# A change to a kernel

A Trainium2 kernel in Tile for eight cores. Each change is traced through the code before it is run; then its result is given, and at the end why.

## The inputs

From the reference program:

~~~python
D_MODEL = 1024
BATCH = 1
SEQ = 256
DEPTH = 2
DEC_BATCH = 1
DEC_SEQ = 256
PAST_LEN = 128
HA = 8
D_NOPE = 64
D_ROPE = 32
D_V = 64
D_CQ = 384
D_C = 256
ROPE_BASE = 10000.0
QB = 128
MLA_SCALE = (D_NOPE + D_ROPE) ** -0.5
HB = 8
KVB = 2
GQ = HB // KVB
HD = 64
WINDOW = 128
WB = 128
WIN_SCALE = HD ** -0.5
NUM_BUCKETS = 32
MAX_DIST = 128
N_GROUPS = 4
EPG = 8
N_EXPERTS = N_GROUPS * EPG
TOP_K = 2
D_EXPERT = 256
MOE_BLK = 256
SPLITS = [D_CQ, D_CQ + D_C, D_CQ + D_C + D_ROPE,
          D_CQ + D_C + D_ROPE + HB * HD,
          D_CQ + D_C + D_ROPE + HB * HD + KVB * HD,
          D_CQ + D_C + D_ROPE + HB * HD + 2 * KVB * HD,
          D_CQ + D_C + D_ROPE + HB * HD + 2 * KVB * HD + D_MODEL]
N_IN = SPLITS[-1] + D_MODEL
EPS = 1e-6
NEG = -1e30
kernel_name = 'hybrid_mla_wingqa_hiermoe_encoder'
_drawn_inputs = setup_float32
def setup_float32(seed: int = 0) -> dict:
    key = jax.random.key(0)
    ks = jax.random.split(key, 24)
    L, D, F, E = DEPTH, D_MODEL, D_EXPERT, N_EXPERTS
    def nrm(k, shape, scale):
        return jax.random.normal(k, shape, jnp.float32) * scale
    return {
        'x_prompt': nrm(ks[0], (BATCH, SEQ, D), 1.0),
        'x_sample': nrm(ks[1], (DEC_BATCH, DEC_SEQ, D), 1.0),
        'rel_bias': nrm(ks[2], (NUM_BUCKETS, HB), 0.5),
        'ln_mix': 1.0 + nrm(ks[3], (L, D), 0.02),
        'w_in': nrm(ks[4], (L, D, N_IN), D ** -0.5),
        'ln_cq': 1.0 + nrm(ks[5], (L, D_CQ), 0.02),
        'ln_ckv': 1.0 + nrm(ks[6], (L, D_C), 0.02),
        'w_uq': nrm(ks[7], (L, D_CQ, HA * (D_NOPE + D_ROPE)), D_CQ ** -0.5),
        'w_ukv': nrm(ks[8], (L, D_C, HA * (D_NOPE + D_V)), D_C ** -0.5),
        'w_oa': nrm(ks[9], (L, HA * D_V, D), (HA * D_V) ** -0.5),
        'sink': nrm(ks[10], (L, HB), 0.5),
        'w_ob': nrm(ks[11], (L, HB * HD, D), (HB * HD) ** -0.5),
        'w_out': nrm(ks[12], (L, D, D), D ** -0.5),
        'ln_ffn': 1.0 + nrm(ks[13], (L, D), 0.02),
        'w_gr': nrm(ks[14], (L, D, N_GROUPS), D ** -0.5),
        'b_gr': nrm(ks[15], (L, N_GROUPS), 0.01),
        'w_er': nrm(ks[16], (L, D, E), D ** -0.5),
        'b_er': nrm(ks[17], (L, E), 0.01),
        'w_gate': nrm(ks[18], (L, E, D, F), D ** -0.5),
        'w_up': nrm(ks[19], (L, E, D, F), D ** -0.5),
        'w_down': nrm(ks[20], (L, E, F, D), F ** -0.5),
        'ln_final': 1.0 + nrm(ks[21], (D,), 0.02),
    }
def setup_float32(seed=0):
    import zlib
    import numpy as np
    out = dict(_drawn_inputs(seed))
    spreads = {}
    factors = {'ln_mix': 3.139,
     'ln_cq': 4.628,
     'sink': 41.064,
     'b_gr': 11.657,
     'ln_final': 20.648,
     'b_er': 3.184}
    for name, (base, spread) in spreads.items():
        noise = np.random.default_rng([zlib.crc32(name.encode()), seed]).standard_normal(out[name].shape)
        drawn = base * np.exp(spread * noise) if base else spread * noise
        out[name] = __import__('jax').numpy.asarray(drawn.astype(out[name].dtype))
    for name, factor in factors.items():
        out[name] = (out[name] * factor).astype(out[name].dtype)
    return out
def setup_inputs():
    return {k: jnp.asarray(v).astype(jnp.bfloat16) for k, v in setup_float32(0).items()}
~~~

## The kernel

This version passes the check below. Parts that the changes do not touch are left out, as marked.

~~~python
import math
import numpy as np
import ml_dtypes
import concourse.bass as bass
import concourse.tile as tile
from concourse import mybir
from concourse.kernels.custom_comms.mesh import tile_mesh_allgather_device, tile_mesh_alltoall_device
BF = mybir.dt.bfloat16
HF = mybir.dt.float16
F32 = mybir.dt.float32
I32 = mybir.dt.int32
ALU = mybir.AluOpType
ACTF = mybir.ActivationFunctionType
AX = mybir.AxisListType
CORES = [list(range(8))]
ALLAX = ("core_a", "core_b", "hbm")
L = 2
EPS = 1e-6
MLA_SCALE = 96 ** -0.5
SLOT = 64
WIN = 4
BIG = 1024.0
NEG = -1e30
C_CQ, C_CKV, C_KR, C_QB, C_KB, C_VB, C_GA, C_GB = 0, 384, 640, 672, 1184, 1312, 1440, 2464
def input_shard_spec():
    return {
        "x_prompt": (None, ("core_b", "hbm"), None),
        "x_sample": (None, ("core_b", "hbm"), None),
        "w_gate": (None, ALLAX, None, None),
        "w_up": (None, ALLAX, None, None),
        "w_down": (None, ALLAX, None, None),
    }
def bc(ap, axis, n):
    shp = list(ap.shape)
    shp[axis] = n
    return ap.broadcast_to(shp)
def _bucket(rel):
    n = np.abs(rel)
    nf = np.maximum(n, 1).astype(np.float32)
    v = np.log(nf / np.float32(8)) / np.float32(math.log(16.0)) * np.float32(8)
    large = np.minimum(8 + v.astype(np.int32), 15)
    return np.where(rel > 0, 16, 0) + np.where(n < 8, n, large)
def _tables():
# ... lines 44 to 51 left out
    cs = np.zeros((4, 32, 2, 64), np.float32)
# ... lines 53 to 69 left out
    cst[:, 384:448] = np.arange(64)[None] - BIG
    return oh, cs.reshape(128, 128), sel.reshape(128, 128), cst
def kernel(tc, ins, outs):
    nc = tc.nc
    PE, V, S, G, SY = nc.tensor, nc.vector, nc.scalar, nc.gpsimd, nc.sync
    oh_np, cs_np, sel_np, cst_np = _tables()
    bf = ml_dtypes.bfloat16
    oh_d = nc.inline_tensor(oh_np.astype(bf), name="c_oh")
    cs_d = nc.inline_tensor(cs_np, name="c_cs")
    sel_d = nc.inline_tensor(sel_np.astype(bf), name="c_sel")
    cst_d = nc.inline_tensor(np.ascontiguousarray(cst_np[:, :384]).astype(np.float16), name="c_cst")
    iota_d = nc.inline_tensor(np.ascontiguousarray(cst_np[:, 384:448]).astype(np.float16), name="c_iota")
    bias_d = nc.dram_tensor("bias_scratch", [8, 320], BF)
    pid = nc.partition_id()
    pb = pid % 4
    ps4 = pid // 4
    from contextlib import ExitStack
    with ExitStack() as es:
# ... lines 88 to 92 left out
        fp_pool = es.enter_context(tc.psum_pool(name="psf", bufs=1))
        es.enter_context(tc.manual_schedule(engines={mybir.EngineType.PE, mybir.EngineType.Activation, mybir.EngineType.DVE}))
        inflight = []
        win_now = [WIN]
        SYNC = mybir.DependencyInfo(mybir.DependencyClass.Sync, mybir.DependencyReason.DATA)
        holds = {}
        def wload(out, in_, hold=None):
            d = SY.dma_start(out=out, in_=in_)
            if hold in holds:
                tc.add_manual_dep(d.ins, holds.pop(hold).name, SYNC, reason="exchange first")
            w = win_now[0]
            if len(inflight) >= w:
                tc.add_manual_dep(d.ins, inflight[-w].name, SYNC, reason="load window")
            inflight.append(d.ins)
        def bank(shape, dt=F32, name="bank"):
            return pp.tile(shape, dt, name=name, tag="bank")
        xa = ap.tile([64, 2, 1024], BF, name="xa", tag="t4", bufs=5)
        SY.dma_start(out=xa[:, 0, :], in_=ins["x_prompt"][0])
        SY.dma_start(out=xa[:, 1, :], in_=ins["x_sample"][0])
        rb = cpool.tile([33, 8], BF, name="rb")
        V.memset(rb[32:33, :], 1.0)
        oht = cpool.tile([33, 320], BF, name="oht")
        cst = cpool.tile([128, 384], HF, name="cst")
        S.dma_start(out=cst[:], in_=cst_d[:, :])
        sel = cpool.tile([64, 2, 64], BF, name="sel")
        S.dma_start(out=sel[:], in_=sel_d[bass.ds(ps4 * 64, 64), :].rearrange("p (a b) -> p a b", a=2))
        gv = cpool.tile([64, 128], BF, name="gv")
        V.memset(gv[:], 0.0)
        S.dma_start(out=gv[0:16, :], in_=ins["ln_mix"].rearrange("l (k p) -> (l k) p", p=128))
        G.dma_start(out=gv[16:22, :], in_=ins["ln_cq"].rearrange("l (k p) -> (l k) p", p=128))
        G.dma_start(out=gv[22:26, :], in_=ins["ln_ckv"].rearrange("l (k p) -> (l k) p", p=128))
        gv2 = cpool.tile([64, 128], BF, name="gv2")
        V.memset(gv2[:], 0.0)
        ones = cpool.tile([128, 128], BF, name="ones")
        V.memset(ones[:], 1.0)
        one32 = cpool.tile([128, 128], F32, name="one32")
        V.memset(one32[:], 1.0)
        mhalf = cpool.tile([128, 1], F32, name="mhalf")
        V.memset(mhalf[:], -0.5)
        warm = cpool.tile([128, 512], BF, name="warm")
        V.memset(warm[:], 0.0)
        wps = fp_pool.tile([128, 512], F32, name="wps")
        def fill(n):
            for _ in range(n):
                PE.matmul(wps[:], lhsT=warm[:, 0:128], rhs=warm[:], start=True, stop=True)
        cstb = cpool.tile([128, 128], BF, name="cstb")
        V.tensor_copy(cstb[:], cst[:, 0:128])
        identb = cstb[:]
        id32 = cpool.tile([128, 128], F32, name="id32")
        V.tensor_copy(id32[:], cst[:, 0:128])
        flipb = cpool.tile([128, 128], BF, name="flipb")
# ... lines 144 to 146 left out
        gain = cpool.tile([128, 2, 64], F32, name="gain")
        bias = cpool.tile([128, 4, 256], BF, name="bias")
        sink8 = cpool.tile([128, 2, 4], F32, name="sink8")
        browb = cpool.tile([128, 2, 36], F32, name="browb")
        fill(12)
        x = ap.tile([128, 8, 64], F32, name="x", tag="x", bufs=2)
        xps = bank([128, 8, 64])
        for k in range(8):
            for m in range(2):
                PE.matmul(xps[:, k, :], lhsT=xa[:, m, k * 128:(k + 1) * 128], rhs=sel[:, m, :], start=(m == 0), stop=(m == 1))
        gps = bank([128, 64], BF)
        PE.transpose(gps[:], gv[:], identb[0:64, 0:64])
        V.tensor_copy(gain[:, 0, :], gps[:])
        bsb = cpool.tile([8, 320], BF, name="bsb")
        def gained(src, K, g0, g1=0):
            xg = ap.tile([128, K, 64], F32, name="xg", tag="t2", bufs=3)
            V.tensor_tensor(xg[:], src, bc(gain[:, g1, g0:g0 + K].rearrange("p (k o) -> p k o", o=1), 2, 64), ALU.mult)
            return xg
        def mean_sq(terms, nfeat, M=64):
            ss = bank([M, 1])
            for i in range(M // 64):
                mmsum(ss[64 * i:64 * i + 64, :], [(t, one32[:, 0:1]) for t in terms])
            nt = ap.tile([M, 4], F32, name="nt", tag="nt", bufs=4)
            return ss, nt
        def diag(y, y2=None):
            dg = ap.tile([64, 64], F32, name="dg", tag="dg", bufs=2)
            if y2 is None:
                V.tensor_scalar(dg[:], id32[0:64, 0:64], y, None, ALU.mult)
            else:
                V.tensor_scalar(dg[:], id32[0:64, 0:64], y, y2, ALU.mult, ALU.mult)
            return dg
        def spread(dg):
            rs_ = bank([128, 1, 64])
            PE.matmul(rs_[:, 0, :], lhsT=one32[0:64, :], rhs=dg[:], start=True, stop=True)
            return rs_
        def mmsum(out, terms, first=True, last=True):
            for n, (a, b) in enumerate(terms):
                PE.matmul(out, lhsT=a, rhs=b, start=(first and n == 0), stop=(last and n == len(terms) - 1))
        keep = {}
        def load_mixer(l):
            win_now[0] = 4 if l == 0 else 3
            win = ins["w_in"][l].rearrange("(k p) n -> p k n", p=128)
            wz = wpool.tile([128, 8, 1440], BF, name="wz")
            for a, b, n in ((C_CKV, C_QB, 2), (C_KB, C_GA, 2), (0, C_CKV, 2), (C_QB, C_KB, 4)):
                for i in range(n):
                    c = slice(8 // n * i, 8 // n * (i + 1))
                    wload(out=wz[:, c, a:b], in_=win[:, c, a:b])
                if l == 0 and a == C_KB:
                    cs = keep["cs"] = cpool.tile([128, 2, 64], F32, name="cs")
                    SY.dma_start(out=cs[96:128], in_=cs_d[bass.ds(pb * 32, 32), :].rearrange("p (a b) -> p a b", a=2))
                    SY.dma_start(out=cs[64:96], in_=cs_d[bass.ds(pb * 32, 32), :].rearrange("p (a b) -> p a b", a=2))
                    SY.dma_start(out=oht[:], in_=oh_d[:, bass.ds(192 - pb * 64, 320)])
                    SY.dma_start(out=rb[0:32, :], in_=ins["rel_bias"][:, :])
            wuq = wpool.tile([128, 3, 8, 128], BF, name="wuq")
            for i in range(3):
                wload(out=wuq[:, i, :, 0:96], in_=ins["w_uq"][l][128 * i:128 * i + 128, :].rearrange("p (h c) -> p h c", c=96), hold="rows")
            wukv = wpool.tile([128, 2, 1024], BF, name="wukv")
            for i in range(2):
                wload(out=wukv[:, i], in_=ins["w_ukv"][l][128 * i:128 * i + 128, :])
            if l == 0:
                sink = keep["sink"] = cpool.tile([128, 2, 4], BF, name="sink")
                for i in range(2):
                    SY.dma_start(
                        out=sink[64 * i:64 * i + 64],
                        in_=bc(ins["sink"][:, 4 * i:4 * i + 4].rearrange("(o l) h -> o l h", o=1), 0, 64),
                    )
            woa = wpool.tile([128, 4, 1024], BF, name="woa")
            wob = wpool.tile([128, 4, 1024], BF, name="wob")
            wout = wpool.tile([128, 8, 1024], BF, name="wout")
            wkr = wpool.tile([128, 8, 64], BF, name="wkr")
            wukT = wpool.tile([64, 2, 8, 128], BF, name="wukT")
            wgs = [mpool.tile([128, 6144], BF, name="wm") for _ in range(3)]
            wgv = [w[:].rearrange("p (k n) -> p k n", n=2048) for w in wgs]
            def load_gate(m):
                for k in range(8):
                    wload(out=wgv[k // 3][:, k % 3, 1024 * m:1024 * m + 1024], in_=win[:, k, C_GA + 1024 * m:C_GA + 1024 * m + 1024], hold="gate")
            def load_ob():
                for i in range(2):
                    wobv = ins["w_ob"][l][256 * i:256 * i + 256, :].rearrange("(j p) n -> p j n", p=64)
                    for j in range(2):
                        wload(out=wob[64 * i:64 * i + 64, 2 * j:2 * j + 2], in_=wobv[:, 2 * j:2 * j + 2])
            def load_oa():
                for i in range(4):
                    wload(out=woa[:, i], in_=ins["w_oa"][l][128 * i:128 * i + 128, :])
                for i in range(8):
                    wload(out=wout[:, i], in_=ins["w_out"][l][128 * i:128 * i + 128, :])
            if l == 0:
                load_gate(0)
                load_ob()
                load_gate(1)
                load_oa()
            else:
                load_ob()
                load_oa()
# ... lines 241 to 243 left out
            if l == 0:
                SY.dma_start(out=gv2[0:16, :], in_=ins["ln_ffn"].rearrange("l (k p) -> (l k) p", p=128))
                SY.dma_start(out=gv2[16:24, :], in_=ins["ln_final"].rearrange("(k p) -> k p", p=128))
                iota = keep["iota"] = cpool.tile([128, 64], HF, name="iota")
                SY.dma_start(out=iota[:], in_=iota_d[:, :])
                brow = keep["brow"] = cpool.tile([1, 2, 36], BF, name="brow")
                wr = keep["wr"] = cpool.tile([128, 2, 8, 36], BF, name="wr")
                for lz in range(L):
                    SY.dma_start(out=brow[:, lz, 0:4], in_=ins["b_gr"][lz:lz + 1, :])
                    SY.dma_start(out=brow[:, lz, 4:36], in_=ins["b_er"][lz:lz + 1, :])
                    SY.dma_start(out=wr[:, lz, :, 0:4], in_=ins["w_gr"][lz].rearrange("(k p) e -> p k e", p=128))
                    SY.dma_start(out=wr[:, lz, :, 4:36], in_=ins["w_er"][lz].rearrange("(k p) e -> p k e", p=128))
            return wz, wkr, wuq, wukv, wukT, woa, wob, wout, wgv
        def load_experts(l):
            ew = []
            for e in range(4):
                wme = mpool.tile([128, 6144], BF, name="wm")
                wgu = wme[:, 0:4096].rearrange("p (k n) -> p k n", k=8)
                wdn = wme[:, 4096:6144].rearrange("p (k n) -> p k n", k=2)
                for i in range(2):
                    c = slice(4 * i, 4 * i + 4)
                    wload(out=wgu[:, c, 0:256], in_=ins["w_gate"][l, e].rearrange("(k p) n -> p k n", p=128)[:, c])
                    wload(out=wgu[:, c, 256:512], in_=ins["w_up"][l, e].rearrange("(k p) n -> p k n", p=128)[:, c])
                for i in range(2):
                    wload(out=wdn[:, i], in_=ins["w_down"][l, e][128 * i:128 * i + 128, :])
                ew.append((wgu, wdn))
            return ew
        def prepare(l):
            wz, wkr, wuq, wukv, wukT = wts[:5]
            V.tensor_copy(wkr[:, :, 0:32], wz[:, :, C_KR:C_KR + 32])
            V.tensor_copy(wkr[:, :, 32:48], wz[:, :, C_KR + 16:C_KR + 32])
            V.tensor_copy(wkr[:, :, 48:64], wz[:, :, C_KR:C_KR + 16])
        def prepare_heads(l):
            wz, wkr, wuq, wukv, wukT = wts[:5]
            for kt in range(3):
                V.tensor_copy(wuq[:, kt, :, 96:112], wuq[:, kt, :, 80:96])
                V.tensor_copy(wuq[:, kt, :, 112:128], wuq[:, kt, :, 64:80])
            for kt in range(2):
                tp = bank([64, 8, 128], BF)
                for hh in range(8):
                    PE.transpose(tp[:, hh, :], wukv[:, kt, 128 * hh:128 * hh + 64], identb)
                S.copy(wukT[:, kt], tp[:])
        wts = load_mixer(0)
        cs, sink, iota, brow, wr = (keep[n] for n in ("cs", "sink", "iota", "brow", "wr"))
        ew = load_experts(0)
        xs = xps
        for l in range(L):
            wz, wkr, wuq, wukv, wukT, woa, wob, wout, wgv = wts
            full = l == 0
            parts = range(2 if full else 1)
            KB, VB, CK, KR = (0, 1, 4, 8) if full else (0, 1, 2, 4)
            NS = 9 if full else 5
            AD = F32 if full else HF
            hg = ap.tile([128, 8, 64], F32, name="xg", tag="t2", bufs=3)
            sq = ap.tile([128, 8, 64], F32, name="sq", tag="t2", bufs=3)
            sr = ap.tile([128, 2, 64], F32, name="sr", tag="sr")
            h = ap.tile([128, 8, 64], HF, name="h", tag="h", bufs=1)
            halves = (slice(0, 4), slice(4, 8))
            for n, c in enumerate(halves):
                S.activation(sq[:, c], xs[:, c], ACTF.Square)
                V.tensor_tensor(hg[:, c], xs[:, c], bc(gain[:, 0, 8 * l + c.start:8 * l + c.stop].rearrange("p (k o) -> p k o", o=1), 2, 64), ALU.mult)
                S.copy(h[:, c], hg[:, c])
            for n, c in enumerate(halves):
                V.tensor_reduce(sr[:, n, :], sq[:, c].rearrange("p k t -> p t k"), AX.X, ALU.add)
            hs = [h]
            if full:
                hl = ap.tile([128, 8, 64], HF, name="hl", tag="hl")
                for c in halves:
                    V.tensor_tensor(hl[:, c], hg[:, c], h[:, c], ALU.subtract)
                hs.append(hl)
            if l == 0:
                S.copy(x[:], xs[:])
                prepare(0)
            def split(dst, src, p=slice(0, 128)):
                if full:
                    S.copy(dst[0], src)
                    V.tensor_tensor(dst[1], src, dst[0], ALU.subtract)
                else:
                    S.copy(dst[0], src)
            def zmm(out, w):
                mmsum(out, [(w(k), hx[:, k, :]) for hx in hs for k in range(8)])
            kvs = ap.tile([128, NS, 64], HF, name="kvs", tag="kvs")
            V.memset(kvs[:, KR, :], 0.0)
            ckv = bank([128, 2, 64])
            for hx in hs:
                for c in halves:
                    for j in range(2):
                        for k in range(c.start, c.stop):
                            PE.matmul(ckv[:, j, :], lhsT=wz[:, k, C_CKV + 128 * j:C_CKV + 128 * j + 128], rhs=hx[:, k, :], start=(hx is h and j == 0 and k == 0), stop=(hx is hs[-1] and j == 1 and k == 7))
            ss, nt0 = mean_sq([sr[:, 0, :], sr[:, 1, :]], 1024)
            V.tensor_scalar(nt0[:, 0:1], ss[:], 1.0 / 1024, EPS, ALU.mult, ALU.add)
            r0 = nt0[:, 1:2]
            G.tensor_tensor(r0, nt0[:, 0:1], mhalf[0:64, :], ALU.pow)
            sqk = ap.tile([128, 2, 64], F32, name="sqk", tag="sqk")
            S.activation(sqk[:], ckv[:], ACTF.Square)
            ckg = ap.tile([128, 2, 64], F32, name="ckg", tag="ckg")
# ... lines 340 to 348 left out
            rbc = ap.tile([128, 1, 64], F32, name="rbc", tag="rbc")
            V.tensor_copy(rbc[:], rp[:])
            csr = ap.tile([128, 2, 64], F32, name="csr", tag="csr")
            V.tensor_tensor(csr[64:128], cs[64:128], bc(rbc[64:128], 1, 2), ALU.mult)
            krt = ap.tile([96, 2, 64], F32, name="krt", tag="krt")
            V.tensor_tensor(krt[64:96, 0, :], kr[64:96], csr[64:96, 0, :], ALU.mult)
            V.tensor_tensor(krt[64:96, 1, :], kr[96:128], csr[96:128, 1, :], ALU.mult)
            if full:
                V.tensor_tensor(krt[64:96, 0, :], krt[64:96, 0, :], krt[64:96, 1, :], ALU.add)
                V.tensor_copy(kvs[64:96, KR, :], krt[64:96, 0, :])
                V.tensor_tensor(kvs[96:128, KR, :], krt[64:96, 0, :], kvs[64:96, KR, :], ALU.subtract)
            else:
                V.tensor_tensor(kvs[64:96, KR, :], krt[64:96, 0, :], krt[64:96, 1, :], ALU.add)
            kvb = bank([128, 2, 64])
            zmm(kvb[:, 0, :], lambda k: wz[:, k, C_KB:C_KB + 128])
            zmm(kvb[:, 1, :], lambda k: wz[:, k, C_VB:C_VB + 128])
            dgk = diag(ntk[:, 1:2], r0)
            kbz = ap.tile([128, 2, 64], F32, name="kbz", tag="kbz")
            V.tensor_tensor(kbz[:] if full else kvs[:, 0:2, :], kvb[:], bc(rbc[:], 1, 2), ALU.mult)
            if full:
                split((kvs[:, 0:2, :], kvs[:, 2:4, :]), kbz[:])
            rk = spread(dgk)
            ckf = ap.tile([128, 2, 64], F32, name="ckf", tag="ckf")
            V.tensor_tensor(ckf[:] if full else kvs[:, CK:CK + 2, :], ckg[:], bc(rk[:], 1, 2), ALU.mult)
            if full:
                split((kvs[:, CK:CK + 2, :], kvs[:, CK + 2:CK + 4, :]), ckf[:])
            kvall = ap.tile([128, 8, 64 * NS], HF, name="kvall", tag="s8", bufs=1)
            tile_mesh_allgather_device(tc, kvall[:], kvs[:].rearrange("p k t -> p (k t)"), "R p f -> S p R f", replica_groups=CORES, stream="m")
            if l == 0:
                bps = bank([8, 320])
                PE.matmul(bps[:], lhsT=rb[:], rhs=oht[:], start=True, stop=True)
                S.copy(bsb[:], bps[:])
                S.dma_start(out=bias_d[:, :], in_=bsb[:])
                biasf = ap.tile([128, 4, 256], BF, name="biasf", tag="t2", bufs=3)
                for i in range(2):
                    src = bias_d[4 * i:4 * i + 4, :]
                    srcap = bass.AP(tensor=src.tensor, offset=4 * i * 320, ap=[[1, 64], [320, 4], [1, 256]])
                    S.dma_start(out=biasf[64 * i:64 * i + 64], in_=srcap)
            cq = bank([128, 3, 64])
            for j in range(3):
                zmm(cq[:, j, :], lambda k: wz[:, k, 128 * j:128 * j + 128])
            if not full:
                hn = ap.tile([128, 8, 64], HF, name="hn", tag="htok")
                V.tensor_tensor(hn[:], hg[:], bc(rbc[:], 1, 8), ALU.mult)
            cqz = ap.tile([128, 3, 64], F32, name="cqz", tag="cqz")
            V.tensor_tensor(cqz[:], cq[:], bc(rbc[:], 1, 3), ALU.mult)
            cqg = ap.tile([128, 3, 64], F32, name="cqg", tag="cqg")
            cqh = ap.tile([128, 2, 3, 64], HF, name="cqh", tag="cqh")
            V.tensor_tensor(cqg[:] if full else cqh[:, 0], cqz[:], bc(gain[:, 0, 16 + 3 * l:19 + 3 * l].rearrange("p (k o) -> p k o", o=1), 2, 64), ALU.mult)
            if full:
                split((cqh[:, 0], cqh[:, 1]), cqg[:])
            sqq = ap.tile([128, 3, 64], F32, name="sqq", tag="sqq")
# ... lines 401 to 403 left out
            for j in range(4):
                for k in range(8):
                    for hx in hs:
                        for i in range(2):
                            PE.matmul(qb[64 * i:64 * i + 64, j, :], lhsT=wzq[:, k, j, i, :], rhs=hx[:, k, :], start=(k == 0 and hx is h), stop=(k == 7 and hx is hs[-1]))
            if l == 0:
                prepare_heads(0)
            qp = bank([128, 8, 64])
            for hh in range(8):
                mmsum(qp[:, hh, :], [(wuq[:, kt, hh, :], cqh[:, q, kt, :]) for q in parts for kt in range(3)])
            ssq, ntq = mean_sq([sqq[:, k, :] for k in range(3)], 384, M=128)
            qbz = ap.tile([128, 4, 64], F32, name="qbz", tag="qbz")
            qbh = ap.tile([128, 2, 4, 64], HF, name="qbh", tag="qbh")
            V.tensor_tensor(qbz[:] if full else qbh[:, 0], qb[:], bc(rbc[:], 1, 4), ALU.mult)
            if full:
                split((qbh[:, 0], qbh[:, 1]), qbz[:])
            qn = ap.tile([128, 2, 8, 64], HF, name="qn", tag="qn")
            split((qn[0:64, 0], qn[0:64, 1]), qp[0:64])
            qr = ap.tile([96, 2, 8, 64], F32, name="qr", tag="t4", bufs=5)
            V.tensor_tensor(qr[64:96, 1], qp[96:128], bc(cs[96:128, 1:2, :], 1, 8), ALU.mult)
            V.tensor_tensor(qr[64:96, 0], qp[64:96], bc(cs[64:96, 0:1, :], 1, 8), ALU.mult)
            if full:
                V.tensor_tensor(qr[64:96, 0], qr[64:96, 0], qr[64:96, 1], ALU.add)
                split((qn[64:96, 0], qn[64:96, 1]), qr[64:96, 0])
                S.copy(qn[96:128, 0], qn[64:96, 0])
            else:
                V.tensor_tensor(qn[64:96, 0], qr[64:96, 0], qr[64:96, 1], ALU.add)
            V.tensor_scalar(ntq[:, 0:1], ssq[:], 1.0 / 384, EPS, ALU.mult, ALU.add)
            rq = ntq[:, 1:2]
# ... lines 433 to 435 left out
            ql = ap.tile([128, 2, 2, 8, 64], HF, name="ql", tag="ql")
            for kt in range(2):
                lp = bank([128, 8, 64])
                for hh in range(8):
                    mmsum(lp[:, hh, :], [(wukT[:, kt, hh, :], qn[0:64, q, hh, :]) for q in parts])
                if full:
                    split((ql[:, 0, kt], ql[:, 1, kt]), lp[:])
                elif kt:
                    V.tensor_copy(ql[:, 0, kt], lp[:])
                else:
                    S.copy(ql[:, 0, kt], lp[:])
            gt = ap.tile([128, 2, 8, 64], F32, name="gt", tag="t4", bufs=5)
            def gates(m):
                gp = bank([128, 8, 64])
                for d in range(8):
                    wd = [wgv[k // 3][:, k % 3, 1024 * m + 128 * d:1024 * m + 128 * d + 128] for k in range(8)]
                    mmsum(gp[:, d, :], [(wd[k], hx[:, k, :]) for hx in (hs if full else [hn]) for k in range(8)])
                if full:
                    V.tensor_tensor(gt[:, m], gp[:], bc(rbc[:], 1, 8), ALU.mult)
                    S.activation(gt[:, m], gt[:, m], ACTF.Tanh, scale=0.5)
                else:
                    S.activation(gt[:, m], gp[:], ACTF.Tanh, scale=0.5)
            if l == 0:
                for jp in range(2):
                    fps = bank([128, 2, 256])
                    PE.matmul(fps[:], lhsT=flipb[:], rhs=biasf[:, 2 * jp:2 * jp + 2, :], start=True, stop=True)
                    S.copy(bias[:, 2 * jp:2 * jp + 2, :], fps[:])
                S.activation(sink8[:], sink[:], ACTF.Copy, scale=8.0)
            gates(0)
            if l:
                gates(1)
            kvv = kvall[:].rearrange("p r (s t) -> p s r t", s=NS)
            kv = ap.tile([128, NS, 4, 64], HF, name="kv", tag="kv")
            for a, b in ((0, CK), (CK, NS)):
                V.tensor_copy(kv[:, a:b], kvv[:, a:b, bass.ds(ps4 * 4, 4), :])
            def kvf(sl, p=slice(0, 128)):
                return kv[p, sl].rearrange("p r t -> p (r t)")
            sps = [[], []]
            for jp in range(2):
                sp = bank([128, 2, 256])
                PE.matmul(sp[:], lhsT=identb, rhs=bias[:, 2 * jp:2 * jp + 2, :], start=True, stop=False)
                for jj in range(2):
                    j = 2 * jp + jj
                    for t, (qx, sl) in enumerate(((0, KB), (1, KB), (0, KB + 2)) if full else ((0, KB),)):
                        for i in range(2):
                            q = slice(64 * i, 64 * i + 64)
                            PE.matmul(sp[q, jj, :], lhsT=qbh[q, qx, j, :], rhs=kvf(sl, q), start=False, stop=(jj == 1 and t == (2 if full else 0)))
                sps[1].append(sp)
            for jp in range(2):
                sp = bank([128, 2, 256])
                for jj in range(2):
                    j = 2 * jp + jj
                    pair = slice(2 * j, 2 * j + 2)
                    terms = [(ql[:, qx, kt, pair, :], kvf(sl + kt)) for qx, sl in (((0, CK), (1, CK), (0, CK + 2)) if full else ((0, CK),)) for kt in range(2)]
                    if full:
                        terms += [(qn[64:128, 0, pair, :], kvf(KR, slice(64, 128))), (qn[64:96, 1, pair, :], kvf(KR, slice(64, 96)))]
                    else:
                        terms.append((qn[64:96, 0, pair, :], kvf(KR, slice(64, 96))))
                    mmsum(sp[:, jj, :], [(a.rearrange("p h t -> p (h t)"), b) for a, b in terms])
                sps[0].append(sp)
            vbp = bank([128, 2, 128])
            for t in range(2):
                mmsum(vbp[:, t, :], [(kvf(VB + 2 * q)[:, 128 * t:128 * t + 128], ident) for q in parts])
            vps = []
            wv = wukv[:].rearrange("p k (h c) -> p k h c", c=128)
            for t in range(2):
                vp = bank([128, 512])
                mmsum(vp[:], [(kvf(CK + 2 * q + kt)[:, 128 * t:128 * t + 128], wv[:, kt, :, 64:128]) for q in parts for kt in range(2)])
                vps.append(vp)
            Pb = ap.tile([128, 2, 4, 256], AD, name="P", tag="r8", bufs=1)
            class Soft:
                def __init__(s, br):
                    s.br = br
                    s.P = Pb[:, br]
                    s.mx = ap.tile([128, 4], F32, name="mx", tag="mx", bufs=2)
                    s.nm = ap.tile([128, 4], F32, name="nm", tag="nm", bufs=2)
                    s.den = ap.tile([128, 4], F32, name="den", tag="den", bufs=2)
                    s.dgp = ap.tile([128, 4, 128], AD, name="dgp", tag="t2", bufs=3)
                def half(s, jp):
                    c = slice(2 * jp, 2 * jp + 2)
                    scale = 0.125 if s.br else sca
                    V.tensor_reduce(s.mx[:, c], sps[s.br][jp][:], AX.X, ALU.max)
                    if s.br:
                        V.tensor_tensor(s.mx[:, c], s.mx[:, c], sink8[:, l, c], ALU.max)
                        V.tensor_scalar(s.nm[:, c], s.mx[:, c], -0.125, None, ALU.mult)
                    else:
                        V.tensor_scalar(s.nm[:, c], s.mx[:, c], sca, -1.0, ALU.mult, ALU.mult)
                    for j in (2 * jp, 2 * jp + 1):
                        S.activation(s.P[:, j, :], sps[s.br][jp][:, j % 2, :], ACTF.Exp, bias=s.nm[:, j:j + 1], scale=scale, accum_out=s.den[:, j:j + 1])
                def sinks(s):
                    s.ds = ap.tile([128, 4], F32, name="ds_", tag="ds_")
                    V.tensor_tensor(s.ds[:], sink8[:, l, :], s.mx[:], ALU.subtract)
                    S.activation(s.ds[:], s.ds[:], ACTF.Exp, scale=0.125)
                def norm(s):
                    if s.br:
                        V.tensor_tensor(s.den[:], s.den[:], s.ds[:], ALU.add)
                    V.reciprocal(s.den[:], s.den[:])
                    for j in range(4):
                        V.tensor_scalar(s.dgp[:, j, :], id32[:] if full else ident, s.den[:, j:j + 1], None, ALU.mult)
                def turn(s):
                    PT = ap.tile([128, 2, 4, 128], AD, name="PT", tag="t4", bufs=5)
                    for kt in range(2):
                        ptp = bank([128, 4, 128])
                        for j in range(4):
                            PE.matmul(ptp[:, j, :], lhsT=s.P[:, j, 128 * kt:128 * kt + 128], rhs=s.dgp[:, j, :], start=True, stop=True)
                        if kt:
                            V.tensor_copy(PT[:, kt], ptp[:])
                        else:
                            S.copy(PT[:, kt], ptp[:])
                    return PT
            mt = ap.tile([128, 2, 8, 64], F32, name="mt", tag="t4", bufs=5)
            def weigh(br, PT):
                op = bank([128, 4, 64])
                for j in range(4):
                    for i in range(2):
                        hh = 2 * j + i
                        c = slice(64 * i, 64 * i + 64)
                        mmsum(op[c, j, :], [(va[:, kt, hh * 64:hh * 64 + 64] if br == 0 else vb[:, kt, c], PT[:, kt, j, c]) for kt in range(2)])
                o = ap.tile([128, 2, 4, 64], HF, name="o", tag="o", bufs=2)
                split((o[:, 0], o[:, 1]), op[:])
                return o
            parts_ = parts
            def project(m, w, o, np_):
                for p in range(np_):
                    n = 8 // np_
                    yp = bank([128, n, 64])
                    for d in range(n):
                        dd = 128 * (p * n + d)
                        mmsum(yp[:, d, :], [(w[:, j, dd:dd + 128], o[:, q, j, :]) for q in parts_ for j in range(4)])
                    c = slice(p * n, p * n + n)
                    V.scalar_tensor_tensor(mt[:, m, c], gt[:, m, c], 1.0, yp[:], ALU.add, ALU.mult)
            sb, sa = Soft(1), Soft(0)
            sb.half(0)
            sb.half(1)
            sb.sinks()
            sa.half(0)
            vb = ap.tile([128, 2, 128], AD, name="vb", tag="vb")
            V.tensor_copy(vb[:], vbp[:])
            sb.norm()
            sa.half(1)
            va = ap.tile([128, 2, 512], AD, name="va", tag="t4", bufs=5)
            V.tensor_copy(va[:, 0], vps[0][:])
            S.copy(va[:, 1], vps[1][:])
            PTb = sb.turn()
            if l == 0:
                gates(1)
            sa.norm()
            ob = weigh(1, PTb)
            PTa = sa.turn()
            project(1, wob, ob, 1)
            oa = weigh(0, PTa)
            project(0, woa, oa, 2)
            mg = ap.tile([128, 2, 8, 64], HF, name="mg", tag="mg")
            xo = [bank([128, 4, 64]) for _ in range(2)]
            if l == 0:
                gps = bank([128, 64], BF)
                PE.transpose(gps[:], gv2[:], identb[0:64, 0:64])
                V.tensor_copy(gain[:, 1, :], gps[:])
                bps2 = bank([128, 2, 36])
                PE.matmul(bps2[:], lhsT=ones[0:1, :], rhs=brow[:], start=True, stop=True)
                V.tensor_copy(browb[:], bps2[:])
            for n, c in enumerate(halves):
                if full:
                    mgt = ap.tile([128, 4, 64], F32, name="mgt", tag="qbz")
                    V.tensor_tensor(mgt[:], mt[:, 0, c], mt[:, 1, c], ALU.add)
                    split((mg[:, 0, c], mg[:, 1, c]), mgt[:])
                else:
                    V.tensor_tensor(mg[:, 0, c], mt[:, 0, c], mt[:, 1, c], ALU.add)
                for q in parts:
                    for d in range(8):
                        for k in range(c.start, c.stop):
                            PE.matmul(xo[d // 4][:, d % 4, :], lhsT=wout[:, k, 128 * d:128 * d + 128], rhs=mg[:, q, k, :], start=(n == 0 and q == 0 and d % 4 == 0 and k == 0), stop=(n == 1 and q == parts[-1] and d % 4 == 3 and k == 7))
            fill(6)
            x1 = ap.tile([128, 8, 64], F32, name="x1", tag="x", bufs=2)
            for n, c in enumerate(halves):
                V.scalar_tensor_tensor(x1[:, c], xo[n][:], 0.5, x[:, c], ALU.mult, ALU.add)
            def token_major(src, g0, dt_):
                f = gained(src, 8, g0, 1)
                sq = ap.tile([128, 8, 64], BF, name="sqb", tag="ql")
                G.tensor_tensor(sq[:], src, src, ALU.mult)
                hi = ap.tile([128, 8, 64], HF, name="h2", tag="h", bufs=1)
                S.copy(hi[:], f[:])
                htp = bank([128, 4, 128], HF)
                for k in range(8):
                    PE.transpose(htp[64 * (k // 4):64 * (k // 4) + 64, k % 4, :], hi[:, k, :], ident)
                ss = bank([128, 1])
                for i in range(2):
                    mmsum(ss[64 * i:64 * i + 64, :], [(sq[:, k, :], ones[:, 0:1]) for k in range(8)])
                sv = ap.tile([128, 2], F32, name="sv", tag="sv")
# ... lines 625 to 628 left out
            def scaled(htp, ry, dt_):
                tok = ap.tile([128, 512], dt_, name="tok", tag="htok")
                V.tensor_scalar(tok[:], htp[:].rearrange("p k c -> p (k c)"), ry, None, ALU.mult)
                return tok
            htp, h2f, h2, ry = token_major(x1[:], 8 * l, HF)
            h2l = ap.tile([128, 8, 64], HF, name="h2l", tag="hl")
            V.tensor_tensor(h2l[:], h2f[:], h2[:], ALU.subtract)
            htok = scaled(htp, ry, HF)
            h2all = ap.tile([128, 2, 8, 256], HF, name="h2all", tag="r8", bufs=1)
            def gather_tokens(c):
                tile_mesh_allgather_device(tc, h2all[:, c], htok[:, 256 * c:256 * c + 256], "R p f -> S p R f", replica_groups=CORES, stream="mn"[c])
            gather_tokens(0)
            lg = bank([128, 36])
            for i in range(2):
                mmsum(lg[64 * i:64 * i + 64, :], [(hx[:, k, :], wr[:, l, k, :]) for hx in (h2, h2l) for k in range(8)])
            fill(18)
            lgs = ap.tile([128, 36], F32, name="lgs", tag="lgs")
            V.scalar_tensor_tensor(lgs[:], lg[:], ry, browb[:, l, :], ALU.mult, ALU.add)
            st = ap.tile([128, 16], F32, name="st", tag="st")
            m8 = ap.tile([128, 8], F32, name="m8", tag="m8")
            gm = ap.tile([128, 4], F32, name="gm", tag="gm")
            em = ap.tile([128, 32], F32, name="em", tag="em")
            pe_ = ap.tile([128, 32], F32, name="pe_", tag="pe_")
            ge = ap.tile([128, 4], F32, name="ge", tag="ge")
# ... lines 653 to 660 left out
            gt_ = ap.tile([128, 32], F32, name="gt_", tag="gt_")
# ... lines 662 to 664 left out
            gout = ap.tile([128, 8, 4], F32, name="gout", tag="gout")
            V.tensor_scalar(gout[:].rearrange("p r e -> p (r e)"), gt_[:], st[:, 6:7], None, ALU.mult)
            gin = ap.tile([128, 8, 4], F32, name="gin", tag="gin")
            tile_mesh_alltoall_device(tc, gin[:], gout[:], replica_groups=CORES, stream="g")
            gather_tokens(1)
            mask = ap.tile([128, 8, 4], HF, name="mask", tag="mask")
            V.tensor_scalar(mask[:], gin[:], 0.0, None, ALU.is_gt)
            gb = ap.tile([128, 8, 4], HF, name="gb", tag="gb")
# ... lines 673 to 677 left out
            posm = ap.tile([128, 8, 4], HF, name="posm", tag="posm")
            V.scalar_tensor_tensor(posm[:], mask[:], -BIG, pos[:], ALU.mult, ALU.add)
            fill(5)
            oh = ap.tile([128, 8, 4, 64], HF, name="oh", tag="t4", bufs=5)
# ... lines 682 to 688 left out
            xe = ap.tile([128, 8, 256], HF, name="xe", tag="t4", bufs=5)
# ... lines 690 to 699 left out
            for e in range(4):
                wgu, wdn = ew[e]
                if e % 2 == 0:
                    hm = ap.tile([128, 2, 2, 64], HF, name="hm", tag="hm", bufs=2)
# ... lines 704 to 707 left out
                th = ap.tile([128, 2, 64], F32, name="th", tag="th", bufs=2)
# ... lines 709 to 715 left out
            gsb = ap.tile([128, 2], F32, name="gsb", tag="gsb")
# ... lines 717 to 721 left out
            ohT = ap.tile([128, 2, 512], HF, name="ohT", tag="t2", bufs=3)
            V.tensor_copy(ohT[:], otp[:].rearrange("p a r t -> p a (r t)"))
            y = ap.tile([128, 2, 1024], HF, name="y", tag="t4", bufs=5)
            def down(c, pr):
                yp = bank([128, 512])
                for f in range(2):
                    for i in range(2):
                        PE.matmul(yp[64 * i:64 * i + 64, :], lhsT=hms[pr][:, i, f, :], rhs=ew[2 * pr + i][1][:, f, 512 * c:512 * c + 512], start=(f == 0), stop=(f == 1))
                if pr:
                    S.activation(y[:, pr, 512 * c:512 * c + 512], yp[:], ACTF.Copy, scale=gsb[:, pr:pr + 1])
                else:
                    V.tensor_scalar(y[:, pr, 512 * c:512 * c + 512], yp[:], gsb[:, pr:pr + 1], None, ALU.mult)
            mrs = []
            msb = ap.tile([128, 2, 8, 4, 64], HF, name="msb", tag="s8", bufs=1)
            mrb = ap.tile([128, 2, 8, 256], HF, name="mrb", tag="r8", bufs=1)
# ... lines 737 to 761 left out
            x2 = ap.tile([128, 8, 64], F32, name="x2", tag="x", bufs=2)
# ... lines 763 to 769 left out
        fall = ap.tile([128, 8, 512], BF, name="fall", tag="r8", bufs=1)
# ... lines 771 to 776 left out
~~~

## The check

Each version is built for the chip and then run in the instruction-level simulator with its race detector on. The run must end, and the outputs must be finite and agree with the reference within bounds. A version can fail by a data race, a semaphore race, a deadlock, NaN or inf, wrong values, a read of memory that it has not written, or a refusal by the build. The simulator fills memory that was never written with NaN and refuses most reads of bytes that still belong to an earlier tile. Tile gives a tile its slot at its first write; tiles of one tag take their slots in the order in which the code first writes them, while other ready work may be reordered; a deadlock over slots is found when the kernel is built.

## Change 1, to the kernel above

~~~diff
--- before.py
+++ after.py
@@ -119,6 +119,8 @@
         gv = cpool.tile([64, 128], BF, name="gv")
         V.memset(gv[:], 0.0)
         S.dma_start(out=gv[0:16, :], in_=ins["ln_mix"].rearrange("l (k p) -> (l k) p", p=128))
+        G.dma_start(out=rb[0:32, :], in_=ins["rel_bias"][:, :])
+        G.dma_start(out=oht[:], in_=oh_d[:, bass.ds(192 - pb * 64, 320)])
         G.dma_start(out=gv[16:22, :], in_=ins["ln_cq"].rearrange("l (k p) -> (l k) p", p=128))
         G.dma_start(out=gv[22:26, :], in_=ins["ln_ckv"].rearrange("l (k p) -> (l k) p", p=128))
         gv2 = cpool.tile([64, 128], BF, name="gv2")
@@ -158,6 +160,8 @@
         PE.transpose(gps[:], gv[:], identb[0:64, 0:64])
         V.tensor_copy(gain[:, 0, :], gps[:])
         bsb = cpool.tile([8, 320], BF, name="bsb")
+        bps = bank([8, 320])
+        PE.matmul(bps[:], lhsT=rb[:], rhs=oht[:], start=True, stop=True)
         def gained(src, K, g0, g1=0):
             xg = ap.tile([128, K, 64], F32, name="xg", tag="t2", bufs=3)
             V.tensor_tensor(xg[:], src, bc(gain[:, g1, g0:g0 + K].rearrange("p (k o) -> p k o", o=1), 2, 64), ALU.mult)
@@ -195,8 +199,6 @@
                     cs = keep["cs"] = cpool.tile([128, 2, 64], F32, name="cs")
                     SY.dma_start(out=cs[96:128], in_=cs_d[bass.ds(pb * 32, 32), :].rearrange("p (a b) -> p a b", a=2))
                     SY.dma_start(out=cs[64:96], in_=cs_d[bass.ds(pb * 32, 32), :].rearrange("p (a b) -> p a b", a=2))
-                    SY.dma_start(out=oht[:], in_=oh_d[:, bass.ds(192 - pb * 64, 320)])
-                    SY.dma_start(out=rb[0:32, :], in_=ins["rel_bias"][:, :])
             wuq = wpool.tile([128, 3, 8, 128], BF, name="wuq")
             for i in range(3):
                 wload(out=wuq[:, i, :, 0:96], in_=ins["w_uq"][l][128 * i:128 * i + 128, :].rearrange("p (h c) -> p h c", c=96), hold="rows")
@@ -204,6 +206,11 @@
             for i in range(2):
                 wload(out=wukv[:, i], in_=ins["w_ukv"][l][128 * i:128 * i + 128, :])
             if l == 0:
+                biasf = keep["biasf"] = ap.tile([128, 4, 256], BF, name="biasf", tag="t2", bufs=3)
+                for i in range(2):
+                    src = bias_d[4 * i:4 * i + 4, :]
+                    srcap = bass.AP(tensor=src.tensor, offset=4 * i * 320, ap=[[1, 64], [320, 4], [1, 256]])
+                    SY.dma_start(out=biasf[64 * i:64 * i + 64], in_=srcap)
                 sink = keep["sink"] = cpool.tile([128, 2, 4], BF, name="sink")
                 for i in range(2):
                     SY.dma_start(
@@ -283,8 +290,9 @@
                 for hh in range(8):
                     PE.transpose(tp[:, hh, :], wukv[:, kt, 128 * hh:128 * hh + 64], identb)
                 S.copy(wukT[:, kt], tp[:])
+        G.dma_start(out=bias_d[:, :], in_=bsb[:])
         wts = load_mixer(0)
-        cs, sink, iota, brow, wr = (keep[n] for n in ("cs", "sink", "iota", "brow", "wr"))
+        cs, biasf, sink, iota, brow, wr = (keep[n] for n in ("cs", "biasf", "sink", "iota", "brow", "wr"))
         ew = load_experts(0)
         xs = xps
         for l in range(L):
@@ -305,6 +313,8 @@
                 S.copy(h[:, c], hg[:, c])
             for n, c in enumerate(halves):
                 V.tensor_reduce(sr[:, n, :], sq[:, c].rearrange("p k t -> p t k"), AX.X, ALU.add)
+            if l == 0:
+                S.copy(bsb[:], bps[:])
             hs = [h]
             if full:
                 hl = ap.tile([128, 8, 64], HF, name="hl", tag="hl")
@@ -374,16 +384,6 @@
                 split((kvs[:, CK:CK + 2, :], kvs[:, CK + 2:CK + 4, :]), ckf[:])
             kvall = ap.tile([128, 8, 64 * NS], HF, name="kvall", tag="s8", bufs=1)
             tile_mesh_allgather_device(tc, kvall[:], kvs[:].rearrange("p k t -> p (k t)"), "R p f -> S p R f", replica_groups=CORES, stream="m")
-            if l == 0:
-                bps = bank([8, 320])
-                PE.matmul(bps[:], lhsT=rb[:], rhs=oht[:], start=True, stop=True)
-                S.copy(bsb[:], bps[:])
-                S.dma_start(out=bias_d[:, :], in_=bsb[:])
-                biasf = ap.tile([128, 4, 256], BF, name="biasf", tag="t2", bufs=3)
-                for i in range(2):
-                    src = bias_d[4 * i:4 * i + 4, :]
-                    srcap = bass.AP(tensor=src.tensor, offset=4 * i * 320, ap=[[1, 64], [320, 4], [1, 256]])
-                    S.dma_start(out=biasf[64 * i:64 * i + 64], in_=srcap)
             cq = bank([128, 3, 64])
             for j in range(3):
                 zmm(cq[:, j, :], lambda k: wz[:, k, 128 * j:128 * j + 128])
@@ -418,6 +418,7 @@
             if full:
                 split((qbh[:, 0], qbh[:, 1]), qbz[:])
             qn = ap.tile([128, 2, 8, 64], HF, name="qn", tag="qn")
+            V.memset(qn[96:128, parts[-1]], 0.0)
             split((qn[0:64, 0], qn[0:64, 1]), qp[0:64])
             qr = ap.tile([96, 2, 8, 64], F32, name="qr", tag="t4", bufs=5)
             V.tensor_tensor(qr[64:96, 1], qp[96:128], bc(cs[96:128, 1:2, :], 1, 8), ALU.mult)
@@ -461,8 +462,8 @@
                     PE.matmul(fps[:], lhsT=flipb[:], rhs=biasf[:, 2 * jp:2 * jp + 2, :], start=True, stop=True)
                     S.copy(bias[:, 2 * jp:2 * jp + 2, :], fps[:])
                 S.activation(sink8[:], sink[:], ACTF.Copy, scale=8.0)
-            gates(0)
             if l:
+                gates(0)
                 gates(1)
             kvv = kvall[:].rearrange("p r (s t) -> p s r t", s=NS)
             kv = ap.tile([128, NS, 4, 64], HF, name="kv", tag="kv")
@@ -487,10 +488,7 @@
                     j = 2 * jp + jj
                     pair = slice(2 * j, 2 * j + 2)
                     terms = [(ql[:, qx, kt, pair, :], kvf(sl + kt)) for qx, sl in (((0, CK), (1, CK), (0, CK + 2)) if full else ((0, CK),)) for kt in range(2)]
-                    if full:
-                        terms += [(qn[64:128, 0, pair, :], kvf(KR, slice(64, 128))), (qn[64:96, 1, pair, :], kvf(KR, slice(64, 96)))]
-                    else:
-                        terms.append((qn[64:96, 0, pair, :], kvf(KR, slice(64, 96))))
+                    terms += [(qn[:, q, pair, :], kvf(KR)) for q in parts]
                     mmsum(sp[:, jj, :], [(a.rearrange("p h t -> p (h t)"), b) for a, b in terms])
                 sps[0].append(sp)
             vbp = bank([128, 2, 128])
@@ -576,11 +574,13 @@
             va = ap.tile([128, 2, 512], AD, name="va", tag="t4", bufs=5)
             V.tensor_copy(va[:, 0], vps[0][:])
             S.copy(va[:, 1], vps[1][:])
+            if l == 0:
+                gates(0)
             PTb = sb.turn()
-            if l == 0:
-                gates(1)
             sa.norm()
             ob = weigh(1, PTb)
+            if l == 0:
+                gates(1)
             PTa = sa.turn()
             project(1, wob, ob, 1)
             oa = weigh(0, PTa)
~~~

### Trace

1. The diff, hunk by hunk.
 - a) The loads of `rb[0:32]` and `oht` move onto the gpsimd queue, ahead of the `gv[16:22]` load.
 - b) `bps = bank([8, 320])` and its matmul move ahead of `gained`. The tag is "bank", 1280 bytes per partition.
 - c) The sync loads of `oht` and `rb` are deleted.
 - d) `biasf` (tag t2, 3 slots) and its two DMAs out of `bias_d` move into `load_mixer(0)`, on the sync queue.
 - e) `G.dma_start(out=bias_d[:, :], in_=bsb[:])` is added just before `wts = load_mixer(0)`, and `biasf` is taken from `keep`.
 - f) `S.copy(bsb[:], bps[:])` goes into the layer loop after the `sr` reductions, under `l == 0`.
 - g) The old block after the KV all-gather is deleted.
 - h) `V.memset(qn[96:128, parts[-1]], 0.0)` is added.
 - i) In layer 0 `gates(0)` moves after `va`, and `gates(1)` after `weigh(1, PTb)`.
 - j) The rotary terms become `(qn[:, q, pair, :], kvf(KR))` over all 128 partitions.

2. Hunks a to c. Are all 33 partitions of `rb` and `oht` written before the early matmul? `V.memset(rb[32:33, :], 1.0)` covers row 32, and the gpsimd DMA covers rows 0 to 31. `oht` is written whole, 33 x 320, with offset 192 - 64*pb, which is 192, 128, 64 or 0, as in the deleted line. Both loads are plain copies without a cast (`oh_d` and `rel_bias` are bf16, as are the tiles). Both are traced before the matmul, so Tile's RAW tracking orders it after them. The 320 fp32 output columns fit one 2 KiB bank. The operands are written under the right names.

3. Hunk b, the lifetime of `bps`. It is written before the loop and read by `S.copy(bsb[:], bps[:])` in layer 0. Between them the tensor queue has no bank use that must finish first: `ckv` comes after that copy in trace order. `xps` and `bps` are therefore live together, with `gps` soon released. The bank count of `pp` is in left-out lines; three live banks are fewer than the seven (four `sps`, `vbp`, two `vps`) that the kernel holds later. No wait cycle arises here.

4. Hunk j with h. Does the full 128-row contraction give the same sum? `V.memset(kvs[:, KR, :], 0.0)` clears KR over every partition, and later writes touch only 64:128. So rows 0:64 of `kvf(KR)` are zero and cancel the nope rows of `qn`, which are finite and written by `split`.
 - Layer 0, q = 0: rows 64:96 give q_hi*k_hi, and rows 96:128, from `S.copy(qn[96:128, 0], qn[64:96, 0])`, give q_hi*k_lo.
 - Layer 0, q = 1: rows 64:96 give q_lo*k_hi; rows 96:128 of plane 1 are the memset, since `parts[-1]` is 1.
 - Layer 1: `parts[-1]` is 0, so rows 96:128 of plane 0 are zero, and KR rows 96:128 are zero too.
 
 The sums equal the old ones. The memset starts at partition 96 with 32 rows, in SBUF, and does not overlap the copy into plane 0. That change holds.

5. Hunk i, tag t4 with 5 slots. Up to `mt`, first writes in layer 0 now run `xa`, `qr`, `va`, `gt`, `PTb`, `PTa`, `mt`. Slots: `xa` 1, `qr` 2, `va` 3, `gt` 4, `PTb` 5. `PTa` needs slot 1, and `xa` was last read by the `xps` matmuls. `mt` needs `qr`'s slot, last read when `qn` was formed. `gt[:, 0]` is written by `gates(0)` before `project(0, ...)` reads it, and `gt[:, 1]` by `gates(1)` before `project(1, ...)`. At `gates(0)` every reader of the four `sps` banks, of `vbp` and of `vps` is already traced earlier, so a bank becomes free. Nothing sticks.

6. Hunk d, tag t2 with 3 slots. Order is now `biasf`, `hg`, `sq`, then `dgp` of `sb`, then of `sa` (uses up to there). `biasf` is read last by the flip matmuls, traced before `Soft` writes `dgp`, so its slot comes back. The reads from `bias_d` name offset 4*i*320 and reach at most 63 + 3*320 + 255 = 1278 beyond it, inside the four rows (1280). The addressing is unchanged.

7. Hunks e and f: who writes `bsb` before the DMA reads it? The lines in trace order are:
 - `bsb = cpool.tile([8, 320], BF, name="bsb")`, which writes nothing;
 - `PE.matmul(bps[:], ...)`, which writes PSUM only;
 - `G.dma_start(out=bias_d[:, :], in_=bsb[:])`;
 - `wts = load_mixer(0)`, which holds the two `SY.dma_start(out=biasf[...], in_=srcap)`;
 - `for l in range(L)`, and within l = 0, `S.copy(bsb[:], bps[:])`.
 
 The copy is the only write of `bsb` in the printed code, and it comes after the DMA. Is there an earlier one? The deleted block had copy then DMA; the new code has DMA then copy. No memset of `bsb` exists, in contrast to `gv`, `gv2` and `warm`. The left-out lines 144 to 146 precede the creation of `bsb`, so they cannot write it.

8. What order does Tile then impose? Dependencies follow the access history in the order traced. For the DMA there is no earlier writer of `bsb`, so no RAW edge. For the later copy the DMA is an earlier reader, giving a WAR edge: the copy waits for the DMA. No reordering can place the copy first, since that edge forbids it. So on every schedule the DMA reads 8 x 320 bf16 of `bsb` unwritten.

9. Could that turn into something else first? A slot is given at the first write, and the read has none before it. The build might object to a read of a tile without a slot; the printed lines do not show such a check. A slot wait crossed with the WAR edge would be a build deadlock, also not shown. If the build lets it through, the simulator meets a read of SBUF bytes never written, which is NaN fill. The data would go on into `bias_d`, `biasf`, the flip matmul and the window scores, so NaN would follow if the read itself were not refused.

10. Ordering around `bias_d`: the `biasf` loads are traced after the DMA that writes it, so they have a RAW edge on its completion. No unordered pair exists there, and no semaphore is written by hand in the change.

11. Weighing. Hunks a to d and h to j hold up. The fault is the store of `bsb` traced ahead of its only producer, certain on every schedule and met early, before the layer work. The forecast is a read of never-written memory; a build refusal or NaN downstream are the lesser alternatives.

Verdict before the run: it reads memory that it has not written, or goes out of bounds (chance of passing: 3 in 100).

### Result

The version read memory that it had not written, or went out of bounds.

~~~text
concourse.bass_interp.WorkerFailure: Worker process crashed during simulation: 1 (exit code 1), 2 (exit code 1), 3 (exit code 1), 4 (exit code 1), 5 (exit code 1), 6 (exit code 1), 7 (exit code 1), 8 (exit code 1)
Worker 1 raised RuntimeError: Attempt to read data for sbuf tensor bsb_192 (id: 25) accessed memory that's uninitialized
(The other workers' errors are in this exception's `raised`, and on stderr.)
~~~

## Trying a fix

Step 7 found this fault. The message's "sbuf tensor bsb_192" is `bsb`, read by `G.dma_start(out=bias_d[:, :], in_=bsb[:])`. The repair puts the copy ahead of that store; moving the store down would leave the two `biasf` loads reading unwritten `bias_d`.

~~~diff
--- before.py
+++ after.py
@@ -291,4 +291,5 @@
                     PE.transpose(tp[:, hh, :], wukv[:, kt, 128 * hh:128 * hh + 64], identb)
                 S.copy(wukT[:, kt], tp[:])
+        S.copy(bsb[:], bps[:])
         G.dma_start(out=bias_d[:, :], in_=bsb[:])
         wts = load_mixer(0)
@@ -314,6 +315,4 @@
             for n, c in enumerate(halves):
                 V.tensor_reduce(sr[:, n, :], sq[:, c].rearrange("p k t -> p t k"), AX.X, ALU.add)
-            if l == 0:
-                S.copy(bsb[:], bps[:])
             hs = [h]
             if full:
~~~

The order becomes matmul into `bps`, copy to `bsb`, store to `bias_d`, then the `biasf` loads, each a tracked read after a write. The scalar queue now waits for `rb` and `oht` before its layer work, but those loads wait for nothing in it, and `bps` frees its bank sooner. What remains is a second fault hidden by the first, in the moved gates, the wider rotary contraction or the t2 slots; steps 4 to 6 hold, so that risk is small. Chance of passing: 88 in 100.

The patched version passed the check.

The run confirms that the copy before the store closes the unwritten read and that no second fault shows in the simulator; the patched version was not run on a chip. The patch cures the fault. It gives up the copy's place behind the `sr` reductions, so ScalarE's layer work now stands behind it. Keeping that place would need the store and both `biasf` loads moved below it.

## Why change 1 failed

Rule, from the code's trace order and confirmed by the message: Tile orders conflicting accesses to a tile as the program writes them, so a read put before the only write has no producer to wait for. Before the change the copy stood directly above its `S.dma_start(out=bias_d[:, :], in_=bsb[:])`, which protected the store.

A chip would be harmed too (not run): the DMA would put whatever SBUF held into `bias_d`, and `biasf` and the window scores would use it.

The trace in hindsight. Steps 7 and 8 decided it, and both hold. The sums recount: 63 + 960 + 255 = 1278 in step 6, and four `sps`, `vbp` and two `vps` make seven in step 3.

The result settles step 9's doubts. The build raised no refusal and no slot deadlock, and the read was refused before NaN could travel on. The patched version keeps hunks a to e and g to j, so steps 2, 4 to 6 and 10 also stand in the simulator, but for a slip in step 6: it lists `hg` before `sq`, the order of the `ap.tile` calls. The first write of `sq`, by `S.activation(sq[:, c], ...)`, comes before that of `hg`, so the slots go to `biasf`, `sq`, `hg`. The slip leaves the step's conclusion as it was. Step 3's life of `bps` up to the copy in the loop is gone from it, since its `S.copy` reads `bps` before the loop; for that step there is only the failing version's build, which found no slot deadlock. Step 3 left the bank total to unprinted lines, and step 7 argued past lines 144 to 146 by their position before `bsb` is created.

To carry over. When a store to DRAM scratch is hoisted out of a block, find the write of its source tile under that tile's own name and check that it still stands earlier in the program; Tile cannot make a read wait for a write that the code places after it.
